# A change to a kernel

A Trainium2 kernel in Tile for eight cores. Each change is traced through the code before it is run; then its result is given, and at the end why.

## The inputs

From the reference program:

~~~python
D_MODEL = 1024
BATCH = 1
SEQ = 1024
DEPTH = 2
MEM_TOKENS = 256
N_MIXERS = 2
MIX_WIDTH = 2 * D_MODEL
XATTN_WIDTH = MIX_WIDTH // 4
TOKEN_WIDTH = MIX_WIDTH - XATTN_WIDTH
XATTN_HEADS = 4
XATTN_HEAD_DIM = XATTN_WIDTH // XATTN_HEADS
S5_GROUP = 16
S5_STATE = 64
S5_GROUPS = TOKEN_WIDTH // S5_GROUP
GDN_HEAD_DIM = 128
GDN_V_HEADS = TOKEN_WIDTH // GDN_HEAD_DIM
GDN_QK_HEADS = GDN_V_HEADS // 2
GDN_QK_WIDTH = GDN_QK_HEADS * GDN_HEAD_DIM
CONV_WIDTH = 4
CHUNK = 64
NORM_EPS = 1e-6
S5_IN = 2 * TOKEN_WIDTH + 2 * XATTN_WIDTH
GDN_IN = 2 * GDN_QK_WIDTH + TOKEN_WIDTH + 2 * GDN_V_HEADS + TOKEN_WIDTH + 2 * XATTN_WIDTH
kernel_name = "hybrid_s5_gdn_xattn_trunk"
_first_inputs = setup_float32
_narrow_inputs = setup_float32
~~~

The reference program's inputs, by name, type and shape, before any split over the cores:

~~~text
x: bfloat16 [1, 1024, 1024]
mem: bfloat16 [1, 256, 1024]
norm_w: bfloat16 [2, 1024]
w_out: bfloat16 [2, 2048, 1024]
mem_norm_w: bfloat16 [2, 1024]
w_mem_kv: bfloat16 [2, 1024, 1024]
s5_w_in: bfloat16 [1, 1024, 4096]
s5_lambda_re: bfloat16 [1, 96, 64]
s5_lambda_im: bfloat16 [1, 96, 64]
s5_log_step: bfloat16 [1, 96]
s5_b_re: bfloat16 [1, 96, 64, 16]
s5_b_im: bfloat16 [1, 96, 64, 16]
s5_c_re: bfloat16 [1, 96, 16, 64]
s5_c_im: bfloat16 [1, 96, 16, 64]
s5_d: bfloat16 [1, 1536]
s5_w_glu: bfloat16 [1, 1536, 1536]
s5_b_glu: bfloat16 [1, 1536]
gdn_w_in: bfloat16 [1, 1024, 5656]
gdn_conv_w: bfloat16 [1, 4, 3072]
gdn_a_log: bfloat16 [1, 12]
gdn_dt_bias: bfloat16 [1, 12]
gdn_norm_w: bfloat16 [1, 128]
final_norm_w: bfloat16 [1024]
~~~

## The kernel

This version passes the check below. Parts that the changes do not touch are left out, as marked.

~~~python
import numpy as np
import ml_dtypes
import concourse.bass as bass
from concourse import mybir
BF = mybir.dt.bfloat16
F32 = mybir.dt.float32
ACT = mybir.ActivationFunctionType
ALU = mybir.AluOpType
AX = mybir.AxisListType
GROUP = [list(range(8))]
EPS = 1e-6
PI = float(np.pi)
def input_shard_spec():
    return {}
def _constants():
    p = np.arange(128)
    ti, tj = p[:, None], p[None, :]
    def level(b):
        return (ti // (2 * b) == tj // (2 * b)) & ((ti // b) % 2 == 1) & ((tj // b) % 2 == 0)
    mats = [np.eye(128), -np.eye(128), np.where(ti > tj, -1e30, 0.0), level(1).T]
    mats += [level(b).T for b in (2, 4, 8, 16, 32)]
    pick = np.zeros((128, 24))
# ... lines 23 to 31 left out
def kernel(tc, ins, outs):
    nc = tc.nc
    pid = nc.partition_id()
    out = outs[0]
    from contextlib import ExitStack
    with ExitStack() as es:
        es.enter_context(nc.allow_non_contiguous_dma(reason="small parameter loads"))
        es.enter_context(nc.allow_low_precision(reason="bf16 activations"))
        const = es.enter_context(tc.sbuf_pool(name="const", bufs=1))
        wpool = es.enter_context(tc.sbuf_pool(name="weights", bufs=1))
        psum = es.enter_context(tc.psum_pool(name="psum", bufs=8))
        _body(tc, nc, pid, ins, out, const, wpool, psum)
class _Pools:
    def __init__(self, tc):
        self.tc, self.open = tc, []
    def enter(self, name):
        for p in reversed(self.open):
            p.__exit__(None, None, None)
        a = self.tc.sbuf_pool(name="act" + name, bufs=1, reuse_waits="tile")
        w = self.tc.sbuf_pool(name="work" + name, bufs=2, reuse_waits="tile")
        self.open = [a, w]
        self.act, self.work = a.__enter__(), w.__enter__()
    def leave(self):
        for p in reversed(self.open):
            p.__exit__(None, None, None)
        self.open = []
def _body(tc, nc, pid, ins, out, const, wpool, psum):
    V, S, G, T = nc.vector, nc.scalar, nc.gpsimd, nc.tensor
    keep = const
    P = _Pools(tc)
    P.enter("0")
    def ps(name="ps", dt=F32):
        return psum.tile([128, 512 if dt == F32 else 1024], dt, name=name, tag="ps")
    bulk_list = []
    DEPTH = 4
    def bulk(dst, src, depth=DEPTH):
        i = nc.sync.dma_start(out=dst, in_=src)
        if len(bulk_list) >= depth:
            tc.add_manual_dep(i.ins, bulk_list[-depth].ins.name,
                              mybir.DependencyInfo(mybir.DependencyClass.Sync, mybir.DependencyReason.DATA),
                              reason="bounded prefetch depth")
        bulk_list.append(i)
    x_own = keep.tile([128, 1024], BF, name="x_own")
    x_il = P.act.tile([128, 1024], BF, name="x_il", tag="t3a")
    nc.sync.dma_start(out=x_il[:], in_=ins["x"][0].rearrange("(c t) n -> t c n", t=8)[bass.ds(pid, 1)].rearrange("t c n -> (t c) n"))
    cb_np, cf_np, prev_np, steps_np = _constants()
    cbt = const.tile([128, 9 * 128 + 24], BF, name="cb")
# ... lines 79 to 82 left out
    rows = P.act.tile([44, 128], BF, name="rows")
# ... lines 84 to 86 left out
    cf = const.tile([128, 2, 128], F32, name="cf")
    tri, identf = cf[:, 0, :], cf[:, 1, :]
    steps = P.act.tile([128, 145], F32, name="steps")
    nc.scalar.dma_start(out=steps[:], in_=nc.inline_tensor(steps_np, name="csteps")[:])
    mem = P.act.tile([128, 2, 1024], BF, name="mem", tag="t4a")
    wkv = P.act.tile([128, 2, 8, 128], BF, name="wkv", tag="t4b")
    srows = P.act.tile([38, 128], BF, name="srows")
    lsm = P.act.tile([38, 2], BF, name="lsm")
# ... lines 95 to 102 left out
    braw = P.act.tile([128, 2, 6, 16], BF, name="braw")
    craw = P.act.tile([96, 2, 2, 64], BF, name="craw")
# ... lines 105 to 111 left out
    Bz = P.act.tile([128, 2, 6, 144], BF, name="Bz")
    V.memset(Bz[:], 0.0)
    CA = P.act.tile([128, 2, 6, 160], BF, name="CA")
    V.memset(CA[:, :, :, 0:16], 0.0)
    wA = wpool.tile([128, 8, 1536], BF, name="wA0", tag="A")
    wB = wpool.tile([128, 8, 1024], BF, name="wB0", tag="B")
    wC = wpool.tile([128, 12, 1536], BF, name="wC0", tag="C")
# ... lines 119 to 128 left out
    wG = wpool.tile([128, 8, 1536], BF, name="wG0", tag="A")
    for k in range(8):
        bulk(wG[:, k, :], w_in0[:, k, 1536:3072])
    gnw = const.tile([128, 128], BF, name="gnw")
    alog = const.tile([128, 2, 12], BF, name="alog")
    cwr = const.tile([96, 128], BF, name="cwr")
    prev = const.tile([128, 8], BF, name="prev")
# ... lines 136 to 143 left out
    mhalf = const.tile([128, 64], F32, name="mhalf")
    V.memset(mhalf[:], -0.5)
    def rsqrt(dst, src, n, scale, eps=EPS):
        tmp = P.work.tile([128, n], F32, name="rs_tmp", tag="rs_tmp%d" % n)
        G.tensor_scalar(tmp[:], src, scale, eps, ALU.mult, ALU.add)
        return G.tensor_tensor(dst, tmp[:], mhalf[:, 0:n], ALU.pow)
    epsc = const.tile([128, 1], F32, name="epsc")
    V.memset(epsc[:], EPS)
    def rsqrt_s(dst, src, n, scale):
        tmp = P.work.tile([128, n], F32, name="rs_tmp", tag="rs_tmp%d" % n)
        S.activation(tmp[:], src, ACT.Sqrt, scale=scale, bias=epsc[:])
        V.reciprocal(dst, tmp[:])
    order = tc.manual_schedule(engines={mybir.EngineType.PE})
    order.__enter__()
    colsw = const.tile([128, 44], F32, name="colsw")
# ... lines 159 to 163 left out
    hbg = const.tile([128, 12], F32, name="hbg")
    V.tensor_scalar(hbg[:], colsw[:, 32:44], 0.5, None, ALU.mult)
    dk = wpool.tile([128, 16384], BF, name="dk", tag="D")
# ... lines 167 to 169 left out
    def norm_transpose(x, wcol, tag, rs):
        low = []
        sq = P.work.tile([128, 1024], BF, name="sq", tag="PT", bufs=1)
        ss = P.work.tile([128, 2], F32, name="ss", tag="ss")
        rstd = P.work.tile([128, 1], F32, name="rstd", tag="rstd")
# ... lines 175 to 177 left out
        P.pow = rs(rstd[:], ss[:, 0:1], 1, 1.0 / 1024)
        hT = keep.tile([128, 8, 128], BF, name="hT" + tag, tag="hT")
        hL = keep.tile([128, 8, 128], BF, name="hL" + tag, tag="hL")
        for q in range(2):
            if tag == "0":
                h = dk[:, 1024 * q:1024 * q + 1024].bitcast(F32)
            else:
                h = P.work.tile([128, 512], F32, name="h", tag="hrow", bufs=2)[:]
            if q or tag == "0":
                S.activation(h, x[:, 512 * q:512 * q + 512], ACT.Copy, scale=rstd[:])
            else:
                V.tensor_scalar(h, x[:, 512 * q:512 * q + 512], rstd[:], None, ALU.mult)
            pt = ps("p_ht")
            for k in range(4):
                T.transpose(pt[:, 128 * k:128 * k + 128], h[:, 128 * k:128 * k + 128], identf)
            ptv = pt[:].rearrange("p (k c) -> p k c", k=4)
            for k in range(4 if tag == "0" else 0):
                S.activation(hT[:, 4 * q + k], ptv[:, k], ACT.Copy, scale=wcol[:, 4 * q + k:4 * q + k + 1])
            if tag == "1":
# ... lines 197 to 200 left out
            low_part(hT, hL, wcol, q, ptv)
        return (hT, hL, low) if tag == "0" else (hT, hL)
    def low_part(hT, hL, wcol, q, ptv):
        for k in range(4):
            V.scalar_tensor_tensor(hL[:, 4 * q + k], ptv[:, k], wcol[:, 4 * q + k:4 * q + k + 1], hT[:, 4 * q + k], ALU.mult, ALU.subtract)
    sqi = P.work.tile([128, 1024], BF, name="sqi", tag="PT", bufs=1)
    ssi = P.work.tile([128, 1], F32, name="ssi", tag="ss")
    rsi = P.work.tile([128, 1], F32, name="rsi", tag="rstd")
# ... lines 209 to 211 left out
    hTu = P.act.tile([128, 8, 128], BF, name="hTu", tag="t3b")
# ... lines 213 to 219 left out
    cols = P.act.tile([128, 38], F32, name="cols")
    V.tensor_copy(cols[:], psr[:, 0:38])
    uT = P.act.tile([128, 12, 128], BF, name="uT", tag="xsend")
    U = P.act.tile([128, 12, 128], BF, name="U", tag="U")
    def chan_proj(dst_ps, w, base, hT, n_tiles):
        for k in range(8):
            for j in range(n_tiles):
                T.matmul(dst_ps[j // 4][:, 128 * (j % 4):128 * (j % 4) + 128], lhsT=w[:, k, base + 128 * j:base + 128 * j + 128], rhs=hT[:, k, :],
                         start=(k == 0 and j % 4 == 0), stop=(k == 7 and j % 4 == 3))
    pu = [ps("p_u%d" % i) for i in range(3)]
    chan_proj(pu, wA, 0, hTu, 12)
    for i in range(3):
        S.copy(uT[:, 4 * i:4 * i + 4, :].rearrange("p a b -> p (a b)"), pu[i][:])
    def exchange(dst, src, stream=None, **kw):
        with tc.collective(replica_groups=GROUP, shared_outs=[dst], sems=1, stream=stream) as cc:
            inc = cc.remote_dma_broadcast_einops(dst, src, remote_sem=cc.sems[0], **kw)
            cc.wait_inc(cc.sems[0], inc, acquire=[dst])
    exchange(U[:].rearrange("p g c -> p (g c)"), uT[:].rearrange("p g c -> p (g c)"),
             rearrange="R (S h) f -> S (R h) f", sizes={"h": 16})
    C2t = P.act.tile([128, 2, 6, 16], F32, name="C2t")
# ... lines 240 to 243 left out
    sp = P.act.tile([128, 24, 6], F32, name="sp")
# ... lines 245 to 249 left out
    MAGIC = 12582912.0
# ... lines 251 to 258 left out
    PIC = 3.1415925
# ... lines 260 to 273 left out
    mg = P.act.tile([128, 6, 17], F32, name="mg")
# ... lines 275 to 277 left out
    ph = P.act.tile([128, 2, 6, 145], F32, name="ph", tag="t6")
    EP = P.act.tile([128, 2, 6, 145], F32, name="EP")
# ... lines 280 to 310 left out
    EE = EP[:, :, :, 17:145]
    def cmul(eng, o_re, o_im, a_re, a_im, b_re, b_im, shape):
        n = int(np.prod(shape))
        e = "V" if eng is V else "G"
        def tmp(i):
            t = P.work.tile([128, n], F32, name="cm%d" % i, tag="cm%s%d" % (e, i), bufs=1)[:]
            if len(shape) == 2:
                t = t.rearrange("p (a b) -> p a b", b=shape[1])
            elif len(shape) == 3:
                t = t.rearrange("p (a b c) -> p a b c", b=shape[1], c=shape[2])
            return t
# ... lines 322 to 328 left out
    P17 = P.act.tile([128, 2, 6, 17], F32, name="P17")
# ... lines 330 to 332 left out
    Bb = P.act.tile([128, 2, 6, 16], F32, name="Bb")
# ... lines 334 to 338 left out
    BA = P.act.tile([128, 2, 6, 8, 16], BF, name="BA", tag="t3a")
    for eng, a0, n in ((G, 0, 2), (V, 2, 4)):
        Rb = [Rv[:, i, a0:a0 + n].unsqueeze(3).to_broadcast([128, n, 8, 16]) for i in range(2)]
        Bv = [Bb[:, i, a0:a0 + n].unsqueeze(2).to_broadcast([128, n, 8, 16]) for i in range(2)]
        for i in range(2):
            ct = [P.work.tile([128, n, 8, 16], F32, name="ct%d" % k, tag="cm%s%d" % ("V" if n == 4 else "G", k), bufs=1) for k in range(2)]
            eng.tensor_tensor(ct[0][:], Rb[0], Bv[i], ALU.mult)
            eng.tensor_tensor(ct[1][:], Rb[1], Bv[1 - i], ALU.mult)
            eng.tensor_tensor(BA[:, i, a0:a0 + n], ct[0][:], ct[1][:], ALU.add if i else ALU.subtract)
    def xattn(l, hT, hL, w, out):
        pg = ps("p_gx")
        for k in range(8):
            for j in range(4):
                T.matmul(pg[:, 128 * j:128 * j + 128], lhsT=w[:, k, 512 + 128 * j:640 + 128 * j], rhs=hT[:, k, :],
                         start=(k == 0 and j == 0), stop=(k == 7 and j == 3))
        gt = P.work.tile([128, 512], BF, name="gt", tag="gt", bufs=1)
        gx = P.work.tile([128, 512], BF, name="gx", tag="gx", bufs=1)
# ... lines 356 to 359 left out
        for k in range(8):
            for j in range(4):
                for i, hx in enumerate((hT, hL)):
                    T.matmul(pq[:, 128 * j:128 * j + 128], lhsT=w[:, k, 128 * j:128 * j + 128], rhs=hx[:, k, :],
                             start=(k == 0 and j == 0 and i == 0), stop=(k == 7 and j == 3 and i == 1))
            if k < 7:
                yield
        qT = P.work.tile([128, 2, 512], BF, name="qT", tag="qT", bufs=1)
# ... lines 368 to 371 left out
        Pm = P.work.tile([128, 4, 256], BF, name="Pm", tag="Pm", bufs=1)
        mx = P.work.tile([128, 4], F32, name="mx", tag="mx")
        sm = P.work.tile([128, 4], F32, name="sm", tag="sm")
# ... lines 375 to 394 left out
        PT = P.work.tile([128, 1024], BF, name="PT", tag="PT", bufs=1)
# ... lines 396 to 403 left out
    QT = P.act.tile([128, 2, 6, 128], BF, name="QT", tag="t3b")
    for i in range(2):
        pq = ps("p_q", BF)
        for a in range(6):
            T.transpose(pq[:, 128 * a:128 * a + 128], BA[:, i, a].rearrange("p s h -> p (s h)"), ident)
        (S.copy if i == 0 else V.tensor_copy)(QT[:, i].rearrange("p a f -> p (a f)"), pq[:, 0:768])
    pQ = [[ps("p_Q%d%d" % (i, h)) for h in range(2)] for i in range(2)]
    for i in range(2):
# ... lines 412 to 415 left out
    for a0 in (0, 3):
        Pb = [P9[:, i, a0:a0 + 3].unsqueeze(3).to_broadcast([128, 3, 9, 16]) for i in range(2)]
        Cb = [C2t[:, i, a0:a0 + 3].unsqueeze(2).to_broadcast([128, 3, 9, 16]) for i in range(2)]
        for i in range(2):
            ct = [P.work.tile([128, 3, 9, 16], F32, name="ct%d" % k, tag="cmV%d" % k, bufs=1) for k in range(2)]
# ... lines 421 to 424 left out
            if i == 0:
                V.tensor_tensor(cav, fl[0], fl[1], ALU.subtract)
            else:
                V.scalar_tensor_tensor(cav, fl[0], -1.0, fl[1], ALU.mult, ALU.subtract)
    hT0, hL0, low0 = norm_transpose(x_own[:], nwT(0), "0", rsqrt_s)
    ss2 = P.work.tile([128, 2], F32, name="ss2", tag="ss2")
    rst2 = P.work.tile([128, 2], F32, name="rst2", tag="rst2")
    for a in range(2):
        sq = P.work.tile([128, 1024], BF, name="sq", tag="PT", bufs=1)
# ... lines 434 to 440 left out
    ones = P.act.tile([128, 128], F32, name="ones")
    V.memset(ones[:], 1.0)
    prs = ps("p_rs")
    for a in range(2):
        dgr = P.work.tile([128, 128], F32, name="dgr", tag="cmV3", bufs=1)
        S.activation(dgr[:], identf, ACT.Copy, scale=rst2[:, a:a + 1])
        T.matmul(prs[:, 128 * a:128 * a + 128], lhsT=ones[:], rhs=dgr[:], start=True, stop=True)
    rsb = P.work.tile([128, 256], F32, name="rsb", tag="cmV2", bufs=1)
    S.copy(rsb[:], prs[:, 0:256])
    zx0 = keep.tile([128, 512], BF, name="zx0", tag="zx")
    att = xattn(0, hT0, hL0, wB, zx0[:])
    next(att)
    MT = P.act.tile([128, 12, 128], BF, name="MT")
    V.memset(MT[:], 0.0)
    Rd = P.act.tile([128, 12, 32], BF, name="Rd")
    m32 = P.act.tile([128, 2, 32], BF, name="m32")
# ... lines 457 to 460 left out
    for q in range(4):
# ... lines 462 to 465 left out
        for m in range(3):
            g = 6 * (q // 2) + 2 * m + b
            for i in range(2):
                for e in range(2):
                    T.matmul(pk[:, 128 * m:128 * m + 128], lhsT=Bz[sl, i, g // 2, 16 - 16 * e:144 - 16 * e],
                             rhs=CA[sl, i, g // 2, 16 - 16 * e:144 - 16 * e], start=(m == 0 and i == 0 and e == 0), stop=False)
        for m in range(3):
            g = 6 * (q // 2) + 2 * m + b
# ... lines 474 to 482 left out
            S.copy(whl[:, l, 0, k:k + 4], wf)
            G.tensor_tensor(whl[:, l, 1, k:k + 4], wf, whl[:, l, 0, k:k + 4], ALU.subtract)
    for q in range(2):
        low_part(hT0, hL0, nwT(0), q, low0[q])
    zz = P.act.tile([128, 2, 6, 128], F32, name="zz", tag="t6")
    sb = P.act.tile([128, 2, 6, 132], BF, name="sb", tag="t4b")
    G.memset(sb[:, :, :, 0:1], 0.0)
    for h in range(2):
        a0 = 3 * h
        er, ei = EE[:, 0, a0:a0 + 3], EE[:, 1, a0:a0 + 3]
        v3 = lambda t: t.rearrange("p (a c) -> p a c", a=3)
        if h == 0:
            q = [P.work.tile([128, 384], F32, name="rq%d" % i, tag="cmG%d" % i, bufs=1)[:] for i in range(4)]
        else:
            rqa = P.act.tile([128, 2, 384], F32, name="rqa", tag="t3a")
            rqb = P.act.tile([128, 2, 384], F32, name="rqb", tag="t3b")
            q = [rqa[:, 0], rqa[:, 1], rqb[:, 0], rqb[:, 1]]
        V.tensor_tensor(v3(q[0]), v3(pQ[0][h][:, 0:384]), er, ALU.mult)
        V.tensor_tensor(v3(q[1]), v3(pQ[1][h][:, 0:384]), ei, ALU.mult)
        V.tensor_tensor(v3(q[2]), v3(pQ[1][h][:, 0:384]), er, ALU.mult)
        V.tensor_tensor(v3(q[3]), v3(pQ[0][h][:, 0:384]), ei, ALU.mult)
        bb = [P.work.tile([128, 384], F32, name="bb%d" % i, tag="cmV%d" % i, bufs=1) for i in range(2)]
        G.tensor_tensor(bb[0][:], q[0], q[1], ALU.add)
        G.tensor_tensor(bb[1][:], q[2], q[3], ALU.subtract)
        for i in range(2):
            for a in range(3):
                V.tensor_tensor_scan(zz[:, i, a0 + a, :], r8[:, a0 + a:a0 + a + 1].to_broadcast([128, 128]),
                                     bb[i][:, 128 * a:128 * a + 128], 0.0, ALU.mult, ALU.add)
        zr, zi = zz[:, 0, a0:a0 + 3], zz[:, 1, a0:a0 + 3]
        w4 = [P.work.tile([128, 384], F32, name="rw%d" % i, tag="cmG%d" % i, bufs=1) for i in range(4)]
        V.tensor_tensor(v3(w4[0][:]), zr, er, ALU.mult)
        G.tensor_tensor(v3(w4[1][:]), zi, ei, ALU.mult)
        V.tensor_tensor(v3(w4[2][:]), zi, er, ALU.mult)
        G.tensor_tensor(v3(w4[3][:]), zr, ei, ALU.mult)
        V.tensor_tensor(sb[:, 0, a0:a0 + 3, 1:129], v3(w4[0][:]), v3(w4[1][:]), ALU.subtract)
        G.tensor_tensor(sb[:, 1, a0:a0 + 3, 1:129], v3(w4[2][:]), v3(w4[3][:]), ALU.add)
    kvs = P.act.tile([128, 2, 2, 256], BF, name="kvs", tag="kvs")
    for l in range(2):
        pk = ps("p_kv")
        for i in range(2):
            for k in range(8):
                T.matmul(pk[:, 0:256], lhsT=whl[:, l, i, k], rhs=memT[:, k, :], start=(k == 0 and i == 0), stop=(k == 7 and i == 1))
        kf32 = P.work.tile([128, 256], F32, name="kf32", tag="cmV0", bufs=1)
        V.tensor_tensor(kf32[:], pk[:, 0:256], rsb[:], ALU.mult)
        S.copy(kvs[:, l, 0], kf32[:])
        V.tensor_tensor(kvs[:, l, 1], kf32[:], kvs[:, l, 0], ALU.subtract)
    def kv_exchange(l):
        exchange(dk[:, 4096 * l:4096 * l + 4096].rearrange("p (r f) -> p r f", r=8), kvs[:, l].rearrange("p i m -> p (i m)"),
                 repeat="R p f -> S p R f", stream="kv")
    kv_exchange(0)
    for _ in range(8):
        next(att)
    wo0 = ins["w_out"][0]
    wOb = dk[:, 8192:16384].rearrange("p (j n) -> p j n", j=8)
    wOa = wpool.tile([128, 8, 1024], BF, name="wOa", tag="B")
    for w, js in ((wOb, (4, 5, 6, 7)), (wOa, range(8)), (wOb, range(4))):
        for j in js:
            o = 128 * j + (1024 if w is wOb else 0)
            bulk(w[:, j, :], wo0[o:o + 128, :])
    Y = P.act.tile([128, 8, 12, 16], BF, name="Y", tag="xsend")
    for q in range(4):
        py = ps("p_y")
        b = q % 2
        gs = slice(6 * (q // 2) + b, 6 * (q // 2) + b + 5, 2)
        for m in range(3):
            g = 6 * (q // 2) + 2 * m + b
            o = py[:, 128 * m:128 * m + 128]
            T.matmul(o, lhsT=MT[:, g, :], rhs=U[:, g, :], start=True, stop=False)
            sl = slice(64 * b, 64 * b + 64)
            for i in range(2):
                T.matmul(o, lhsT=CA[sl, i, g // 2, 32:160], rhs=sb[sl, i, g // 2, 0:128], start=False, stop=(i == 1))
        S.activation(Y[:, :, gs].rearrange("p r a c -> p a r c"), py[:, 0:384].rearrange("p (a r c) -> p a r c", a=3, c=16), ACT.Gelu_apprx_tanh)
    YS = P.act.tile([128, 8, 192], BF, name="YS", tag="t3a")
    exchange(YS[:], Y[:].rearrange("p r g c -> p (r g c)"), rearrange="R (s h) (S f) -> S (R h) s f", sizes={"h": 16, "S": 8})
    YT = YS[:].rearrange("p s (g c) -> p g s c", c=16)
    pg = [ps("p_g%d" % i) for i in range(3)]
    chan_proj(pg, wG, 0, hT0, 12)
    G0 = P.act.tile([128, 12, 128], BF, name="G0", tag="t4a")
    for i in range(3):
        gt = P.work.tile([128, 512], BF, name="gt0", tag="gt", bufs=1)
        S.activation(gt[:], pg[i][:], ACT.Tanh, scale=0.5)
        V.scalar_tensor_tensor(G0[:, 4 * i:4 * i + 4].rearrange("p a b -> p (a b)"), gt[:], 1.0, pg[i][:], ALU.add, ALU.mult)
    Vm = keep.tile([128, 2, 2, 512], BF, name="Vm", tag="Vm")
    def values(l):
        pv = ps("p_v", BF)
        for mt in range(2):
            for hh in range(4):
                T.transpose(pv[:, 512 * mt + 128 * hh:512 * mt + 128 * hh + 128], kv[l][:, 4 + hh, 0, 128 * mt:128 * mt + 128], ident)
        S.copy(Vm[:, l].rearrange("p a b -> p (a b)"), pv[:])
    values(0)
    kv_exchange(1)
    keys = [kv[0][:, 0:4], None]
    for _ in range(2):
        next(att)
    zT = P.act.tile([128, 12, 128], BF, name="zT", tag="t3b")
    for q in range(3):
        pl = ps("p_l")
        for m in range(4):
            for k in range(12):
                T.matmul(pl[:, 128 * m:128 * m + 128], lhsT=wC[:, k, 512 * q + 128 * m:512 * q + 128 * m + 128], rhs=YT[:, k], start=(k == 0), stop=(k == 11))
        if q == 1:
            next(att)
        tt = P.work.tile([128, 4, 128], BF, name="tt", tag="gt", bufs=1)
        for m in range(4):
            S.activation(tt[:, m], pl[:, 128 * m:128 * m + 128], ACT.Tanh, bias=hbg[:, 4 * q + m:4 * q + m + 1], scale=0.5)
        t4 = tt[:].rearrange("p a (s c) -> p a s c", c=16)
        for m in range(4):
            V.scalar_tensor_tensor(t4[:, m], t4[:, m], 1.0, YT[:, 4 * q + m], ALU.add, ALU.mult)
        for m in range(4):
            nat = lambda t: t[:, 4 * q + m].rearrange("p (c s) -> p s c", s=8)
            V.scalar_tensor_tensor(nat(zT), t4[:, m], 0.25, nat(G0), ALU.mult, ALU.mult)
    po = [ps("p_o0"), ps("p_o1")]
    def out_part(js):
        for j in js:
            t = zT[:, j, :] if j < 12 else zx0[:, 128 * (j - 12):128 * (j - 12) + 128]
            for i in range(2):
                T.matmul(po[i][:], lhsT=t, rhs=(wOa if j < 8 else wOb)[:, j % 8, 512 * i:512 * i + 512], start=(j == 0), stop=(j == 15))
    next(att)
    out_part(range(0, 8))
    for _ in att:
        pass
    out_part(range(8, 12))
    out_part(range(12, 16))
    x1 = keep.tile([128, 1024], F32, name="x1", tag="x1")
    for i in range(2):
        V.tensor_tensor(x1[:, 512 * i:512 * i + 512], po[i][:], x_own[:, 512 * i:512 * i + 512], ALU.add)
    order.__exit__(None, None, None)
    wA1 = wpool.tile([128, 8, 1536], BF, name="wA1", tag="A")
    big = wpool.tile([128, 18432], BF, name="big", tag="C")
    wV1 = big[:, 0:12288].rearrange("p (k n) -> p k n", k=8)
    dgv = big[:, 12288:18432].rearrange("p (j a c) -> p j a c", j=4, a=12)
    wAB = wpool.tile([128, 8, 24], BF, name="wAB")
    w_in1 = ins["gdn_w_in"][0].rearrange("(k p) n -> p k n", p=128)
    bulk(wAB[:], w_in1[:, :, 3072:3096])
    for k in range(8):
        bulk(wA1[:, k, :], w_in1[:, k, 0:1536])
    for k in range(8):
        bulk(wV1[:, k, :], w_in1[:, k, 1536:3072])
    wB1 = wpool.tile([128, 8, 1024], BF, name="wB1", tag="B")
    for k in range(0, 8, 2):
        bulk(wB1[:, k:k + 2, :], w_in1[:, k:k + 2, 4632:5656])
    wC1 = wpool.tile([128, 8, 1536], BF, name="wC1", tag="A")
    for k in range(8):
        bulk(wC1[:, k, :], w_in1[:, k, 3096:4632])
    fnw = const.tile([128, 1024], BF, name="fnw")
    bulk(fnw[:], ins["final_norm_w"][:].partition_broadcast(128))
    P.enter("1")
    cw = const.tile([128, 4, 24], BF, name="cw")
    pcw = ps("p_cw", BF)
    T.transpose(pcw[:, 0:96], cwr[:], ident[0:96, 0:96])
    V.tensor_copy(cw[:].rearrange("p j a -> p (j a)"), pcw[:, 0:96])
    order = tc.manual_schedule(engines={mybir.EngineType.PE})
    order.__enter__()
    hT1, hL1 = norm_transpose(x1[:], nwT(1), "1", rsqrt)
    values(1)
    k1 = keep.tile([128, 4, 2, 256], BF, name="k1")
    S.copy(k1[:], kv[1][:, 0:4])
    keys[1] = k1[:]
    wD1 = wpool.tile([128, 16, 1024], BF, name="wD1", tag="D")
    wo1 = ins["w_out"][1]
    for j in (12, 14, 0, 2, 4, 6, 8, 10):
        bulk(wD1[:, j:j + 2, :], wo1[128 * j:128 * j + 256, :].rearrange("(k p) n -> p k n", p=128))
    dg = P.act.tile([128, 4, 12, 128], BF, name="dg", tag="dg")
    def diag(d, a0, js):
        for j in js:
            for a in (0, 6):
                G.tensor_tensor(d[:, j, a:a + 6], ident.unsqueeze(1).to_broadcast([128, 6, 128]),
                                cw[:, j, a0 + a:a0 + a + 6].unsqueeze(2).to_broadcast([128, 6, 128]), ALU.mult)
    with tc.issue_after(P.pow.ins):
        diag(dg, 0, range(4))
        diag(dgv, 12, range(2))
    pab = ps("p_ab")
    for k in range(8):
        T.matmul(pab[:, 0:24], lhsT=hT1[:, k, :], rhs=wAB[:, k, :], start=(k == 0), stop=(k == 7))
    X = P.act.tile([128, 24, 131], BF, name="X", tag="X")
    hs = P.act.tile([128, 24, 3], BF, name="hs")
    hr = P.act.tile([128, 2, 8, 36], BF, name="hr")
    def qkv_proj(q):
        pj = ps("p_j")
        for k in range(8):
            for m in range(4):
                j = 4 * q + m
                T.matmul(pj[:, 128 * m:128 * m + 128], lhsT=(wA1 if j < 12 else wV1)[:, k, 128 * (j % 12):128 * (j % 12) + 128], rhs=hT1[:, k, :],
                         start=(k == 0 and m == 0), stop=(k == 7 and m == 3))
        pv = pj[:].rearrange("p (m f) -> p m f", m=4)
        (S.copy if q == 4 else V.tensor_copy)(hs[:, 4 * q:4 * q + 4], pv[:, :, 125:128])
        (S.copy if q in (1, 3, 4, 5) else V.tensor_copy)(X[:, 4 * q:4 * q + 4, 3:131], pv)
    def halo(i):
        exchange(hr[:, i], hs[:, 12 * i:12 * i + 12].rearrange("p a b -> p (a b)"), repeat="R p f -> S p R f")
        hm = P.work.tile([128, 12, 3, 8], BF, name="hm", tag="hm", bufs=1)
        V.tensor_tensor(hm[:], hr[:, i].rearrange("p r (a b) -> p a b r", b=3), prev[:].unsqueeze(1).unsqueeze(1).to_broadcast([128, 12, 3, 8]), ALU.mult)
        V.tensor_reduce(X[:, 12 * i:12 * i + 12, 0:3], hm[:], AX.X, ALU.add)
    Z = P.act.tile([128, 24, 128], BF, name="Z", tag="Z")
    def conv(q):
        pc = ps("p_cv")
        for m in range(4):
            a = 4 * q + m
            for j in range(4):
                T.matmul(pc[:, 128 * m:128 * m + 128], lhsT=X[:, a, j:j + 128], rhs=(dg[:, j, a] if a < 12 else dgv[:, j, a - 12]),
                         start=(m == 0 and j == 0), stop=(m == 3 and j == 3))
        S.activation(Z[:, 4 * q:4 * q + 4].rearrange("p m c -> p (m c)"), pc[:], ACT.Silu)
    for q in range(3):
        qkv_proj(q)
    halo(0)
    qkv_proj(3)
    gb = P.act.tile([128, 16, 12], F32, name="gb")
    av, e_, l_, nA, bt, lnb, gc, ngc, eg, glast, edec, egl, sqk, nbeg, tq, tw = [gb[:, i] for i in range(16)]
    S.activation(nA, alog[:, 0, :], ACT.Exp)
    V.tensor_tensor(av, pab[:, 0:12], alog[:, 1, :], ALU.add)
    V.scalar_tensor_tensor(e_, av, -1.0, av, ALU.mult, ALU.min)
    S.activation(e_, e_, ACT.Exp)
    V.tensor_copy(tw, pab[:, 12:24])
    V.scalar_tensor_tensor(tq, tw, -1.0, tw, ALU.mult, ALU.min)
    S.activation(tq, tq, ACT.Exp)
    S.activation(l_, e_, ACT.Ln, bias=1.0)
    S.activation(tq, tq, ACT.Ln, bias=1.0)
    V.scalar_tensor_tensor(l_, av, 0.0, l_, ALU.max, ALU.add)
    V.scalar_tensor_tensor(lnb, tw, 0.0, tq, ALU.min, ALU.subtract)
    g96 = P.act.tile([128, 2, 96], F32, name="g96")
    G.memset(g96[:], 0.0)
    V.scalar_tensor_tensor(l_, l_, -1.0, nA, ALU.mult, ALU.mult)
    for i in range(3):
        V.tensor_copy(g96[:, 0, 32 * i:32 * i + 24].rearrange("p (a b) -> p a b", b=12), l_.unsqueeze(1).to_broadcast([128, 2, 12]))
        V.tensor_copy(g96[:, 1, 32 * i + 12:32 * i + 24], lnb)
    ones = P.act.tile([128, 128], F32, name="ones1")
    G.memset(ones[:], 1.0)
    pgc = ps("p_gc")
    T.matmul(pgc[:, 0:12], lhsT=tri, rhs=l_, start=True, stop=True)
    T.matmul(pgc[:, 16:28], lhsT=ones[:], rhs=l_, start=True, stop=True)
    prow = ps("p_row")
    T.matmul(prow[0:96, 0:128], lhsT=g96[:, 0, :], rhs=tri, start=True, stop=False)
    T.matmul(prow[0:96, 0:128], lhsT=g96[:, 1, :], rhs=identf, start=False, stop=True)
    qkv_proj(4)
    V.tensor_copy(gc, pgc[:, 0:12])
    V.tensor_scalar(ngc, gc, -1.0, None, ALU.mult)
    V.tensor_copy(glast, pgc[:, 16:28])
    R3 = P.act.tile([96, 128], BF, name="R3")
    Rm = P.work.tile([96, 128], BF, name="Rm", tag="Rm", bufs=1)
    Rr = P.work.tile([96, 128], F32, name="Rr", tag="Rr", bufs=1)
# ... lines 722 to 732 left out
    qk = P.act.tile([128, 12, 128], BF, name="qk")
    zsq = P.act.tile([128, 12, 128], BF, name="zsq", tag="zsq")
    ssq = P.work.tile([128, 12], F32, name="ssq", tag="ssq", bufs=1)
    for q in range(3):
# ... lines 737 to 740 left out
        tmp = P.work.tile([128, 4], F32, name="tmp", tag="rs_tmp4")
# ... lines 742 to 752 left out
    DT = P.act.tile([128, 12, 2, 128], BF, name="DT", tag="DT")
# ... lines 754 to 764 left out
    qkT = P.act.tile([128, 12, 128], BF, name="qkT")
# ... lines 766 to 770 left out
    LT = P.act.tile([128, 12, 128], BF, name="LT")
    AT = P.act.tile([128, 12, 128], BF, name="AT")
# ... lines 773 to 780 left out
    NM = big[:, 0:7680].rearrange("p (g l h c) -> p g l h c", g=3, l=5, h=4)
    TT = big[:, 9216:12288].rearrange("p (g i h c) -> p g i h c", g=3, i=2, h=4)
# ... lines 783 to 792 left out
    zx1 = keep.tile([128, 512], BF, name="zx1", tag="zx")
# ... lines 794 to 796 left out
    UW = big[:, 15360:18432].rearrange("p (h f) -> p h f", f=256)
# ... lines 798 to 809 left out
    kq = P.act.tile([128, 2, 12, 128], BF, name="kq", tag="DT")
    kdec, qeg = kq[:, 0], kq[:, 1]
    scal = []
    for h in range(12):
        e = h // 2
        scal.append((vk[:, h, 0:128], Z[:, 12 + h], bt[:, h:h + 1]))
        scal.append((vk[:, h, 128:256], qk[:, 6 + e], nbeg[:, h:h + 1]))
        scal.append((kdec[:, h], qk[:, 6 + e], edec[:, h:h + 1]))
        scal.append((qeg[:, h], qk[:, e], eg[:, h:h + 1]))
    for lev in range(5):
        py = [ps("p_yy") for g in range(3)]
        Yt = [P.work.tile([128, 4, 128], BF, name="Yt", tag="Yt", bufs=4) for g in range(3)]
        for g in range(3):
            for h in range(4):
                T.matmul(py[g][:, 128 * h:128 * h + 128], lhsT=NM[:, g, lev, h], rhs=TT[:, g, 0, h], start=True, stop=True)
            S.copy(Yt[g][:].rearrange("p h c -> p (h c)"), py[g][:])
        if lev in (1, 2, 3):
            conv(2 + lev)
        else:
            next(att, None)
        for g in range(3):
            for i in range(2):
                pz = ps("p_zz")
                for h in range(4):
                    if i == 0:
                        T.matmul(pz[:, 128 * h:128 * h + 128], lhsT=TT[:, g, 1, h], rhs=Yt[g][:, h], start=(h == 0 or g != lev % 3), stop=(g != lev % 3))
                    else:
                        T.matmul(pz[:, 128 * h:128 * h + 128], lhsT=Yt[g][:, h], rhs=TT[:, g, 1, h], start=True, stop=True)
                tn = TT[:, g, i].rearrange("p h c -> p (h c)")
                if i == 0 and g == lev % 3:
                    T.matmul(pz[:], lhsT=nident, rhs=tn, start=False, stop=True)
                    S.activation(tn, pz[:], ACT.Copy, scale=-1.0)
                else:
                    V.tensor_tensor(tn, tn, pz[:], ALU.subtract)
            next(att, None)
    Yt = [P.work.tile([128, 4, 128], BF, name="Yt", tag="Yt", bufs=4) for g in range(3)]
    for g in range(3):
        py = ps("p_yy")
        for h in range(4):
            T.matmul(py[64:128, 64 * h:64 * h + 64], lhsT=LT[0:64, 4 * g + h, 64:128], rhs=TT[0:64, g, 0, h, 0:64], start=True, stop=True)
        S.activation(Yt[g][64:128, :, 0:64], py[64:128, 0:256].rearrange("p (h c) -> p h c", h=4), ACT.Copy, scale=-1.0)
    for g in range(3):
        pz = ps("p_zz")
        for h in range(4):
            T.matmul(pz[0:64, 64 * h:64 * h + 64], lhsT=Yt[g][64:128, h, 0:64], rhs=TT[64:128, g, 1, h, 64:128], start=True, stop=True)
        V.tensor_copy(TT[0:64, g, 1, :, 64:128], pz[0:64, 0:256].rearrange("p (h c) -> p h c", h=4))
    for i, (d, a, b) in enumerate(scal):
        if i % 4 < 1:
            S.activation(d, a, ACT.Copy, scale=b)
        else:
            G.tensor_scalar(d, a, b, 1.0, ALU.mult, ALU.mult)
    wS = wpool.tile([128, 8192], BF, name="wS", tag="B")
    msg = wS[:, 0:3616].rearrange("p (s f) -> p s f", f=452)
    rcv = wS[:, 3616:7232].rearrange("p (s f) -> p s f", f=452)
    PO = P.act.tile([128, 12, 2, 128], BF, name="PO", tag="dg")
    eh = wS[:, 7232:7256].rearrange("p (i h) -> p i h", i=2)
    V.tensor_copy(eh[:, 0], egl)
    V.tensor_tensor(eh[:, 1], egl, eh[:, 0], ALU.subtract)
    ehp = wS[:, 7232:7256].rearrange("p (i a b) -> p a i b", i=2, b=3)
    for o in range(2):
        mv = msg[:].rearrange("p (a o) f -> p a o f", o=2)[:, :, o]
        G.tensor_copy(mv[:, :, 448:450], ehp[:, :, :, 2 * o])
        G.tensor_copy(mv[:, :, 450:452], ehp[:, :, :, 1])
    for q in range(6):
        pu2 = ps("p_uw")
        for m in range(2):
            T.matmul(pu2[:, 256 * m:256 * m + 256], lhsT=TT[:, (2 * q + m) // 4, 1, (2 * q + m) % 4], rhs=vk[:, 2 * q + m], start=True, stop=True)
        (S.copy if q % 2 else V.tensor_copy)(UW[:, 2 * q:2 * q + 2].rearrange("p h f -> p (h f)"), pu2[:])
    for h in range(12):
        U_, nW = UW[:, h, 0:128], UW[:, h, 128:256]
        po = ps("p_ab2")
        T.matmul(po[:, 0:128], lhsT=nW, rhs=kdec[:, h], start=True, stop=True)
        T.matmul(po[:, 128:256], lhsT=kdec[:, h], rhs=U_, start=True, stop=True)
        T.matmul(po[:, 256:384], lhsT=nW, rhs=AT[:, h], start=True, stop=False)
        T.matmul(po[:, 256:384], lhsT=qeg[:, h], rhs=ident, start=False, stop=True)
        T.matmul(po[:, 384:512], lhsT=AT[:, h], rhs=U_, start=True, stop=True)
        p, k = h // 3, h % 3
        if k == 1:
            S.copy(msg[:, 2 * p, 256:448], po[:, 0:192])
            S.copy(msg[:, 2 * p + 1, 256:384], po[:, 0:128])
            S.copy(msg[:, 2 * p + 1, 384:448], po[:, 192:256])
        else:
            S.copy(msg[:, 2 * p + k // 2, 0:256], po[:, 0:256])
        V.tensor_copy(PO[:, h].rearrange("p i c -> p (i c)"), po[:, 256:512])
    for _ in att:
        pass
    G1 = P.act.tile([128, 12, 128], BF, name="G1")
    def gate_mm(pgt, i, ks):
        for k in ks:
            T.matmul(pgt[:], lhsT=hT1[:, k, :], rhs=wC1[:, k, 512 * i:512 * i + 512], start=(k == 0), stop=(k == 7))
    def gate_act(pgt, i, after=None):
        gt = P.work.tile([128, 512], BF, name="gt1", tag="gt", bufs=1)
        S.activation(gt[:], pgt[:], ACT.Silu)
        if after is not None:
            with tc.issue_after(after):
                V.tensor_tensor(G1[:, 4 * i:4 * i + 4], gt[:].rearrange("p (a b) -> p a b", b=128), gnw[:].unsqueeze(1).to_broadcast([128, 4, 128]), ALU.mult)
            return
        V.tensor_tensor(G1[:, 4 * i:4 * i + 4], gt[:].rearrange("p (a b) -> p a b", b=128), gnw[:].unsqueeze(1).to_broadcast([128, 4, 128]), ALU.mult)
    def gate1(i):
        pgt = ps("p_gt")
        gate_mm(pgt, i, range(8))
        gate_act(pgt, i)
    gate1(0)
    pgt1 = ps("p_gt")
    gate_mm(pgt1, 1, range(8))
    exchange(rcv, wS[:, 0:3616], rearrange="R p (S f) -> S p R f", sizes={"S": 8})
    sx = P.act.tile([128, 2, 8, 192], BF, name="sx", tag="X")
    ssend, srecv = sx[:, 0], sx[:, 1]
    Sf = P.act.tile([128, 192], F32, name="Sf")
    ed = P.act.tile([128, 8, 2], F32, name="ed")
    G.memset(ssend[:, 0], 0.0)
    ev = rcv[:, :, 448:452].rearrange("p n (v i) -> p n v i", i=2)
    V.tensor_tensor(ed[:], ev[:, :, :, 0], ev[:, :, :, 1], ALU.add)
    G.tensor_copy(ssend[:, 1, 0:128], rcv[:, 0, 128:256])
    G.tensor_copy(ssend[:, 1, 128:192], rcv[:, 0, 384:448])
    po2 = [ps("p_o0"), ps("p_o1")]
    zx_mm = [(j, i) for j in range(4) for i in range(2)]
    def zx_out(ts):
        for j, i in ts:
            T.matmul(po2[i][:], lhsT=zx1[:, 128 * j:128 * j + 128], rhs=wD1[:, 12 + j, 512 * i:512 * i + 512], start=(j == 0), stop=False)
    pgt2 = ps("p_gt")
    for n in range(1, 7):
        pS = [ps("p_S0"), ps("p_S1")]
        for v, (c0, dv, m0) in enumerate(((0, 128, 0), (128, 64, 256))):
            T.matmul(pS[v][:, 0:dv], lhsT=ident, rhs=rcv[:, n, m0 + 128:m0 + 128 + dv], start=True, stop=False)
            T.matmul(pS[v][:, 0:dv], lhsT=rcv[:, n, m0:m0 + 128], rhs=(rcv[:, 0, m0 + 128:m0 + 128 + dv] if n == 1 else ssend[:, n, c0:c0 + dv]), start=False, stop=True)
        gate_mm(pgt2, 2, (n - 1,))
        zx_out(zx_mm[n - 1:n])
        ssn = ssend[:, n + 1]
        for dst in ((ssn, Sf[:]) if n < 6 else (ssn,)):
            for v, (c0, dv, m0) in enumerate(((0, 128, 0), (128, 64, 256))):
                src = rcv[:, 0, m0 + 128:m0 + 128 + dv] if n == 1 else Sf[:, c0:c0 + dv]
                step = V.scalar_tensor_tensor(dst[:, c0:c0 + dv], src, ed[:, n, v:v + 1], pS[v][:, 0:dv], ALU.mult, ALU.add)
    gate_act(pgt1, 1, step.ins)
    gate_mm(pgt2, 2, (6, 7))
    zx_out(zx_mm[6:])
    gate_act(pgt2, 2)
    exchange(srecv, ssend.rearrange("p n f -> p (n f)"), rearrange="R p (S f) -> S p R f", sizes={"S": 8})
    oz = P.act.tile([128, 2, 12, 128], BF, name="oz", tag="Z")
    og, zT1 = oz[:, 0], oz[:, 1]
    s12 = P.work.tile([128, 2, 12], F32, name="s12", tag="s12", bufs=1)
    osq = P.act.tile([128, 128], BF, name="osq")
    groups = (slice(0, 2), slice(2, 6), slice(6, 9), slice(9, 12))
    poo = []
    pw = ps("p_warm")
    for _ in range(4):
        T.matmul(pw[:], lhsT=ident, rhs=wD1[:, 12, 0:512], start=True, stop=True)
    for g in groups:
        po = ps("p_oo")
        poo.append(po)
        for h in range(g.start, g.stop):
            p, k, m = h // 3, h % 3, h - g.start
            rhs = srecv[:, 2 * p:2 * p + 2, 128:192] if k == 1 else srecv[:, 2 * p + k // 2, 0:128]
            T.matmul(po[:, 128 * m:128 * m + 128], lhsT=PO[:, h, 0], rhs=rhs, start=True, stop=True)
    for _ in range(12):
        T.matmul(pw[:], lhsT=ident, rhs=wD1[:, 12, 0:512], start=True, stop=True)
    def out_mm(js, i):
        for j in js:
            T.matmul(po2[i][:], lhsT=zT1[:, j], rhs=wD1[:, j, 512 * i:512 * i + 512], start=False, stop=(j == 11))
    for n_, (g, po) in enumerate(zip(groups, poo)):
        n = g.stop - g.start
        V.tensor_tensor(og[:, g], po[:, 0:128 * n].rearrange("p (m c) -> p m c", m=n), PO[:, g, 1], ALU.add)
        for h in range(g.start, g.stop):
            if h % 2:
                osv = P.work.tile([128, 128], BF, name="osv", tag="osv", bufs=2)
                V.scalar_tensor_tensor(osv[:], og[:, h], 1.0, og[:, h], ALU.mult, ALU.mult, accum_out=s12[:, 0, h:h + 1])
            else:
                S.activation(osq[:], og[:, h], ACT.Square, accum_out=s12[:, 0, h:h + 1])
        rsqrt(s12[:, 1, g], s12[:, 0, g], n, 1.0 / 128)
    for n_, (g, po) in enumerate(zip(groups, poo)):
        n = g.stop - g.start
        for h in range(g.start, g.stop):
            V.scalar_tensor_tensor(og[:, h], og[:, h], s12[:, 1, h:h + 1], G1[:, h], ALU.mult, ALU.mult)
        pt = ps("p_zt", BF)
        for m in range(n):
            T.transpose(pt[:, 128 * m:128 * m + 128], og[:, g.start + m], ident)
        S.copy(zT1[:, g].rearrange("p a b -> p (a b)"), pt[:, 0:128 * n])
        if n_ in (1, 2):
            for i in range(2):
                out_mm(range(groups[n_ - 1].start, groups[n_ - 1].stop), i)
        if n_ == 3:
            out_mm(range(6, 9), 0)
    out_mm(range(9, 12), 0)
    out_mm(range(6, 12), 1)
    order.__exit__(None, None, None)
    x2 = x1
    for i in range(2):
        V.tensor_tensor(x2[:, 512 * i:512 * i + 512], po2[i][:], x1[:, 512 * i:512 * i + 512], ALU.add)
    sq = P.work.tile([128, 1024], BF, name="sq", tag="PT", bufs=1)
    ss = P.work.tile([128, 2], F32, name="ss", tag="ss")
    rstd = P.work.tile([128, 1], F32, name="rstd", tag="rstd")
    for i in range(2):
        S.activation(sq[:, 512 * i:512 * i + 512], x2[:, 512 * i:512 * i + 512], ACT.Square, accum_out=ss[:, i:i + 1])
    tmpn = P.work.tile([128, 2], F32, name="tmpn", tag="tmpn")
    G.tensor_scalar(tmpn[:, 0:1], ss[:, 0:1], 1.0 / 1024, EPS, ALU.mult, ALU.add)
    G.tensor_scalar(tmpn[:, 1:2], ss[:, 1:2], 1.0 / 1024, tmpn[:, 0:1], ALU.mult, ALU.add)
    G.tensor_tensor(rstd[:], tmpn[:, 1:2], mhalf[:, 0:1], ALU.pow)
    fin = P.work.tile([128, 2, 512], BF, name="fin", tag="Pm", bufs=1)
    allr = wpool.tile([128, 2, 8, 512], BF, name="allr", tag="C")
    xw = wpool.tile([128, 2, 512], F32, name="xw", tag="A")
    for i in range(2):
        V.tensor_tensor(xw[:, i], x2[:, 512 * i:512 * i + 512], fnw[:, 512 * i:512 * i + 512], ALU.mult)
    V.tensor_scalar(fin[:, 0], xw[:, 0], rstd[:], None, ALU.mult)
    S.activation(fin[:, 1], xw[:, 1], ACT.Copy, scale=rstd[:])
    with tc.collective(replica_groups=GROUP, shared_outs=[allr[:]], sems=2) as cc:
        for i in range(2):
            cc.remote_dma_broadcast_einops(allr[:, i], fin[:, i], remote_sem=cc.sems[i], repeat="R p f -> S p R f")
        for i in range(2):
            cc.wait_inc(cc.sems[i], 16, acquire=[allr[:, i]])
    for i in range(2):
        nc.sync.dma_start(out=out[0][:, 512 * i:512 * i + 512].rearrange("(r p) n -> p r n", p=128), in_=allr[:, i])
    P.leave()
~~~

## The check

Each version is built for the chip and then run in the instruction-level simulator with its race detector on. The run must end, and the outputs must be finite and agree with the reference within bounds. A version can fail by a data race, a semaphore race, a deadlock, NaN or inf, wrong values, a read of memory that it has not written, or a refusal by the build. The simulator fills memory that was never written with NaN and refuses most reads of bytes that still belong to an earlier tile. Tile gives a tile its slot at its first write; tiles of one tag take their slots in the order in which the code first writes them, while other ready work may be reordered; a deadlock over slots is found when the kernel is built. The race detector takes semaphore waits and drains, with what follows from them, as order. Queue order serves between TensorE's matmuls and transposes, except in the row-tile case below; on another engine it does not order a compute instruction's write after an earlier compute instruction's read, whatever the distance. It also counts as data races, when nothing orders them, two engines on one PSUM bank and 32-partition quadrant, reads included; two matmuls from different row tiles of one tiling mode into one bank and quadrant; and two Pool instructions in which different Q7 cores both read or both write the same 16 partitions, the cores being counted from each operand's start partition. A wait on an engine's compute instruction covers its earlier compute instructions. Most reads of SBUF or PSUM bytes last written under another tensor's name are refused, padding included.

## Change 1, to the kernel above

~~~diff
--- before.py
+++ after.py
@@ -592,17 +592,18 @@
             nat = lambda t: t[:, 4 * q + m].rearrange("p (c s) -> p s c", s=8)
             V.scalar_tensor_tensor(nat(zT), t4[:, m], 0.25, nat(G0), ALU.mult, ALU.mult)
     po = [ps("p_o0"), ps("p_o1")]
-    def out_part(js):
+    def out_part(js, halves=(0, 1)):
         for j in js:
             t = zT[:, j, :] if j < 12 else zx0[:, 128 * (j - 12):128 * (j - 12) + 128]
-            for i in range(2):
+            for i in halves:
                 T.matmul(po[i][:], lhsT=t, rhs=(wOa if j < 8 else wOb)[:, j % 8, 512 * i:512 * i + 512], start=(j == 0), stop=(j == 15))
     next(att)
     out_part(range(0, 8))
     for _ in att:
         pass
     out_part(range(8, 12))
-    out_part(range(12, 16))
+    for i in range(2):
+        out_part(range(12, 16), (i,))
     x1 = keep.tile([128, 1024], F32, name="x1", tag="x1")
     for i in range(2):
         V.tensor_tensor(x1[:, 512 * i:512 * i + 512], po[i][:], x_own[:, 512 * i:512 * i + 512], ALU.add)
@@ -922,6 +923,7 @@
     V.tensor_tensor(ed[:], ev[:, :, :, 0], ev[:, :, :, 1], ALU.add)
     G.tensor_copy(ssend[:, 1, 0:128], rcv[:, 0, 128:256])
     G.tensor_copy(ssend[:, 1, 128:192], rcv[:, 0, 384:448])
+    sd = P.act.tile([128, 64], F32, name="sd")
     po2 = [ps("p_o0"), ps("p_o1")]
     zx_mm = [(j, i) for j in range(4) for i in range(2)]
     def zx_out(ts):
@@ -939,7 +941,11 @@
         for dst in ((ssn, Sf[:]) if n < 6 else (ssn,)):
             for v, (c0, dv, m0) in enumerate(((0, 128, 0), (128, 64, 256))):
                 src = rcv[:, 0, m0 + 128:m0 + 128 + dv] if n == 1 else Sf[:, c0:c0 + dv]
-                step = V.scalar_tensor_tensor(dst[:, c0:c0 + dv], src, ed[:, n, v:v + 1], pS[v][:, 0:dv], ALU.mult, ALU.add)
+                if v and dst is not ssn:
+                    G.tensor_scalar(sd[:], src, ed[:, n, v:v + 1], 1.0, ALU.mult, ALU.mult)
+                    G.tensor_tensor(dst[:, c0:c0 + dv], sd[:], pS[v][:, 0:dv], ALU.add)
+                else:
+                    step = V.scalar_tensor_tensor(dst[:, c0:c0 + dv], src, ed[:, n, v:v + 1], pS[v][:, 0:dv], ALU.mult, ALU.add)
     gate_act(pgt1, 1, step.ins)
     gate_mm(pgt2, 2, (6, 7))
     zx_out(zx_mm[6:])
~~~

### Trace

1. The diff, in order.
 - Hunk 1, `out_part(js, halves=(0, 1))`: the inner loop runs over `halves`; it touches PSUM tiles `po[0]`, `po[1]`, and reads `zT`, `zx0`, `wOa`, `wOb`.
 - Same hunk, the last call becomes `for i in range(2): out_part(range(12, 16), (i,))`: the order of eight matmuls changes.
 - Hunk 2, `sd = P.act.tile([128, 64], F32, name="sd")`: a new SBUF tile, 256 bytes per partition, own tag, pool `act1` with `bufs=1`.
 - Hunk 3, in the `n` loop: for `v == 1` and `dst is not ssn`, the Vector instruction is replaced by `G.tensor_scalar` into `sd` and `G.tensor_tensor` from `sd` and `pS[1]` into `Sf[:, 128:192]`.

2. Hunk 1, the matmul order. Before, the calls for j = 12..15 ran (12,0),(12,1),(13,0),(13,1)...(15,1). After, they run (12,0),(13,0),(14,0),(15,0),(12,1),(13,1),(14,1),(15,1). Question: does either accumulation group lose its start or stop? `start=(j == 0)` is still issued in `out_part(range(0, 8))` with default halves, once for each bank; j = 1..11 follow with both halves; `stop=(j == 15)` is issued once per half. Each bank sees j in the order 0..15. `po[0]` and `po[1]` are separate tiles of 512 fp32, that is 2 KiB, one bank each, so the start of one clears no bit of the other. The indices are unchanged: `(wOa if j < 8 else wOb)[:, j % 8, ...]` gives `wOb` at 4..7 for j = 12..15, and `zx0` at 128*(j-12), up to 384:512. The same sixteen products land in each bank.

3. Hunk 1, the reader. `V.tensor_tensor(x1[:, 512 * i:...], po[i][:], x_own...)` reads `po[0]`, and may now run while TensorE writes `po[1]`. Two different tiles mean two different banks, and dependencies are per tile, so the read of `po[0]` follows (15,0) and shares no bank with the later matmuls. The loop variable `i` at the outer level is a Python name of `_body`; `out_part` uses its own local `i`, and the next `for i in range(2)` rebinds it. Nothing is lost here.

4. Hunk 2, the space and first write of `sd`. 256 bytes of growth is small, and the tag is the tile's own. The first access in code is the write `G.tensor_scalar(sd[:], ...)` at n = 1; all 64 columns are written before `sd[:]` is read. Slot order on a one-slot tag with one tile gives no cycle.

5. Hunk 3, which passes take the new branch. The loop is `for dst in ((ssn, Sf[:]) if n < 6 else (ssn,))`. Here `ssn = ssend[:, n + 1]` is bound once per trip, so the first element is the same object: `dst is not ssn` is False for it and True for `Sf[:]`.
 - n = 1: `dst = ssn`, v = 0 and v = 1: Vector. `dst = Sf[:]`, v = 0: Vector; v = 1: the Pool pair.
 - n = 3: the same, with `src = Sf[:, 128:192]`.
 - n = 6: only `ssn`, so no Pool instruction.
 The Pool pair thus runs five times, n = 1..5.

6. The operands of the first Pool instruction: `G.tensor_scalar(sd[:], src, ed[:, n, v:v + 1], 1.0, ALU.mult, ALU.mult)`. At n = 1, `src = rcv[:, 0, 384:448]`, bf16 in SBUF, 64 columns; for n = 2..5 it is `Sf[:, 128:192]`, F32 in SBUF. `ed[:, n, 1:2]` is a [128, 1] SBUF scalar in F32, written earlier by `V.tensor_tensor(ed[:], ...)`. The form equals `G.tensor_scalar(d, a, b, 1.0, ALU.mult, ALU.mult)` in the `scal` loop. All of these operands lie in SBUF, with shapes [128, 64]. This instruction is sound by itself.

7. The operands of the second: `G.tensor_tensor(dst[:, c0:c0 + dv], sd[:], pS[v][:, 0:dv], ALU.add)`. The output is `Sf[:, 128:192]`, SBUF. The first input is `sd`, SBUF. The second is `pS[1][:, 0:64]`. Question: where does `pS[1]` live? `pS = [ps("p_S0"), ps("p_S1")]`, and `ps` returns `psum.tile([128, 512 ...], dt, name=name, tag="ps")`, where `psum = es.enter_context(tc.psum_pool(name="psum", bufs=8))`. So the operand is a PSUM tile, written by the two matmuls of the trip. The engine is `G = nc.gpsimd`, bound in `V, S, G, T = nc.vector, nc.scalar, nc.gpsimd, nc.tensor`. The Trainium skill, in "PSUM — Partial Sum Buffer", states that GpSimd has no PSUM read or write port and that a GpSimd operation with a PSUM operand fails the back end's verifier.

8. Could a line move that operand out of PSUM or the instruction to another engine? `G.tensor_tensor` is a named engine, not `nc.any`, so no choice is left. Between the matmuls and the add no copy of `pS[1]` to SBUF is written; `sd` holds only `src * ed`. The other printed `G.` calls take SBUF operands: `G.tensor_copy(ssend[:, 1, 0:128], rcv[:, 0, 128:256])`, `G.tensor_tensor(whl[:, l, 1, ...], wf, ...)` has `wf` from a left-out line, and the `G.tensor_tensor(bb[0][:], q[0], q[1], ALU.add)` calls take work tiles that Vector filled from PSUM first. In this loop the passing version read `pS[v]` only through `V.scalar_tensor_tensor`. The first illegal instruction therefore stands at n = 1, whatever the schedule.

9. Remaining places, taken as if the operand were allowed.
 - `Sf[:, 128:192]` is read by Vector for `ssn` at v = 1 and then written by Pool; Tile tracks the write after read across engines.
 - `sd` written by Pool at trip n + 1 after being read by Pool at n: each core serves its own 16 partitions and both operands start at partition 0, and Tile traces the dependency.
 - `step` is last assigned at n = 6, `ssn`, v = 1, a Vector instruction, so `gate_act(pgt1, 1, step.ins)` still queues a Vector instruction behind a Vector one.
 - The value is `src * ed * 1.0 + pS`, the same algebra as before.
 None of these would fail by itself.

10. Weighing. The matmul reorder keeps both groups whole, and `sd` is written before it is read. One fault remains, certain on every schedule and independent of data: a Pool instruction with an input in PSUM, which the hardware cannot do and the verifier rejects. It is met at build time, before any race, wait or value can be judged. The forecast is a refusal by the build at the `G.tensor_tensor` on `pS[1]`.

Verdict before the run: the build refuses it (chance of passing: 2 in 100).

### Result

The version was refused by the build.

~~~text
   ValueError: I-2760 (InstTensorTensor): ins[1], tensor 'p_S1_2749', is in PSUM, which the Pool engine (nc.gpsimd) cannot read or write, and the compiler refuses it. Issue this instruction on nc.vector or nc.scalar, or give it a tensor in SBUF
~~~

## Trying a fix

Step 7 of the trace found this fault: 'p_S1_2749' is `pS[1]`, passed as ins[1] of the `G.tensor_tensor` at n = 1. A repair must bring those 64 columns into SBUF through ScalarE; moving the add to `nc.vector` would return an instruction per trip to Vector.

~~~diff
--- before.py
+++ after.py
@@ -944,5 +944,6 @@
                 if v and dst is not ssn:
                     G.tensor_scalar(sd[:], src, ed[:, n, v:v + 1], 1.0, ALU.mult, ALU.mult)
-                    G.tensor_tensor(dst[:, c0:c0 + dv], sd[:], pS[v][:, 0:dv], ALU.add)
+                    S.copy(dst[:, c0:c0 + dv], pS[v][:, 0:dv])
+                    G.tensor_tensor(dst[:, c0:c0 + dv], sd[:], dst[:, c0:c0 + dv], ALU.add)
                 else:
                     step = V.scalar_tensor_tensor(dst[:, c0:c0 + dv], src, ed[:, n, v:v + 1], pS[v][:, 0:dv], ALU.mult, ALU.add)
~~~

Pool now sees only `sd` and `Sf`, both in SBUF. The copy overwrites `Sf[:, 128:192]` after Vector and Pool have read the old state, an order that Tile tracks, and Tile keeps the Vector and Scalar reads of the `pS[1]` bank apart. The in-place add is aligned element by element. No space is added beyond the 256 bytes of `sd`; an overflow there, hidden by the refusal, is the main remaining risk, and it is small. Chance of passing: 88 in 100.

The patched version passed the check.

The patched version passed, so the `S.copy` into SBUF cures the fault; it was not run on a chip. Multiply and add stay on Pool, as the change intended, at the price of a Scalar copy and a wait of the add on it. An add on `nc.vector` would also mend it. "An instruction per trip to Vector" holds for n = 1 to 5: at n = 6 the branch is not taken. Besides `sd` and `Sf`, Pool also reads `ed` and, at n = 1, `rcv`; both lie in SBUF as well. The matmul reorder passed along with the rest.

## Why change 1 failed

The deciding rule, that GpSimd can neither read nor write PSUM, stands in both the message and the Trainium skill's page on PSUM. Before the change, `V.scalar_tensor_tensor` did the multiply and the add in one instruction on Vector, an engine with PSUM access, so no Pool instruction of this loop had a PSUM operand.

On a chip. The build refuses this version, so no program exists and nothing reaches a chip.

The trace in hindsight. Steps 7 and 8 decided it: they follow `pS[1]` to the `psum` pool and show that no copy to SBUF stands between the matmuls and the Pool add.

A detail in step 8 is false: the remark that the `bb` calls take "work tiles". For `h == 1`, `q` is taken from `rqa` and `rqb`, which are `P.act` tiles; they are still in SBUF, so the finding stands. Step 6 also ends by giving all operands the shape [128, 64]; `ed[:, n, 1:2]` is [128, 1], as the step itself says earlier, and nothing turns on it.

The input `wf` was left open there, resting on unprinted lines.

The pass of the patched version agrees with steps 2 and 3 on the matmul reorder, with step 4 on the space of `sd`, and with step 9 on the reuse of `sd` by Pool. In step 9, `Sf[:, 128:192]` is written by Pool alone; in the patched version Scalar writes it first and Pool then adds in place, and that order ran clean.

To carry over. When arithmetic is moved to `nc.gpsimd`, trace every operand, the output included, to the pool that allocated it. An input from a PSUM pool must first be brought to SBUF by Vector or Scalar, and the output must lie in SBUF; otherwise the instruction stays on an engine that can access PSUM.
